# A change to a kernel

A Trainium2 kernel in Tile. Each change is traced through the code before it is run; then its result is given, and at the end why.

## The inputs

From the reference program:

~~~python
D_MODEL = 2048
BATCH = 1
SEQ = 512
DEPTH = 1
GRID_W = 64
MIX_DIM = D_MODEL
CONV_DIM = MIX_DIM // 2
NA_HEADS = 16
NA_HEAD_DIM = 64
NA_DIM = NA_HEADS * NA_HEAD_DIM
CONV_K = 31
WIN_H = 8
WIN_W = 16
IN_COLS = 2 * CONV_DIM + 3 * NA_DIM
D_FF = 5632
FFN_K = 3
EPS = 1e-6
kernel_name = "hybrid_conformer_conv_natten_convffn"
_drawn_inputs = setup_inputs
def setup_inputs(seed: int = 0) -> dict:
    key = jax.random.key(seed)
    ks = jax.random.split(key, 18)
    L = DEPTH
    def nrm(k, shape, scale):
        return jax.random.normal(k, shape, jnp.float32) * scale
    return {
        "x": nrm(ks[0], (BATCH, SEQ, D_MODEL), 1.0),
        "attn_norm_g": 1.0 + nrm(ks[1], (L, D_MODEL), 0.02),
        "w_in": nrm(ks[2], (L, D_MODEL, IN_COLS), D_MODEL ** -0.5),
        "conv_dw_w": nrm(ks[3], (L, CONV_K, CONV_DIM), CONV_K ** -0.5),
        "conv_dw_b": nrm(ks[4], (L, CONV_DIM), 0.02),
        "conv_ln_g": 1.0 + nrm(ks[5], (L, CONV_DIM), 0.02),
        "conv_ln_b": nrm(ks[6], (L, CONV_DIM), 0.02),
        "rpb": nrm(ks[7], (L, NA_HEADS, 2 * WIN_H - 1, 2 * WIN_W - 1), 0.1),
        "conv_out_g": 1.0 + nrm(ks[8], (L, CONV_DIM), 0.02),
        "na_out_g": 1.0 + nrm(ks[9], (L, NA_DIM), 0.02),
        "w_out": nrm(ks[10], (L, MIX_DIM, D_MODEL), MIX_DIM ** -0.5),
        "ffn_norm_g": 1.0 + nrm(ks[11], (L, D_MODEL), 0.02),
        "w_up": nrm(ks[12], (L, D_MODEL, 2 * D_FF), D_MODEL ** -0.5),
        "ffn_dw_w": nrm(ks[13], (L, FFN_K, 2 * D_FF), FFN_K ** -0.5),
        "ffn_dw_b": nrm(ks[14], (L, 2 * D_FF), 0.02),
        "w_down": nrm(ks[15], (L, D_FF, D_MODEL), D_FF ** -0.5),
        "final_norm_g": 1.0 + nrm(ks[16], (D_MODEL,), 0.02),
    }
def setup_inputs(seed=0):
    import zlib
    import numpy as np
    out = dict(_drawn_inputs(seed))
    spreads = {}
    factors = {'conv_dw_b': 2.711,
     'conv_ln_g': 4.234,
     'conv_ln_b': 4.912,
     'conv_out_g': 5.575,
     'na_out_g': 5.259,
     'ffn_norm_g': 5.03,
     'ffn_dw_b': 5.051,
     'final_norm_g': 2.902}
    for name, (base, spread) in spreads.items():
        noise = np.random.default_rng([zlib.crc32(name.encode()), seed]).standard_normal(out[name].shape)
        drawn = base * np.exp(spread * noise) if base else spread * noise
        out[name] = __import__('jax').numpy.asarray(drawn.astype(out[name].dtype))
    for name, factor in factors.items():
        out[name] = (out[name] * factor).astype(out[name].dtype)
    return out
~~~

## The kernel

This version passes the check below.

~~~python
from contextlib import ExitStack, contextmanager
import numpy as np
import concourse.bass as bass
import concourse.tile as tile
from concourse import mybir
from concourse.masks import make_identity
from concourse._compat import with_exitstack
F32 = mybir.dt.float32
F32R = mybir.dt.float32r
AF = mybir.ActivationFunctionType
ALU = mybir.AluOpType
AX = mybir.AxisListType
P = 128
D = 2048
S = 512
GW = 64
CONV = 1024
HEADS = 16
DH = 64
NA = 1024
CK = 31
WH = 8
WW = 16
FF = 5632
EPS = 1e-6
KD = D // P
NC_ = CONV // P
NP_ = HEADS // 2
NF = FF // P
U = 8
PAD = CK // 2
KW = 32
BLK = 16
NB = GW // BLK
KC0 = [0, 8, 24, 32]
H = S // 2
CH = 4
NCH = NF // CH
NT = 79
NR = 7
AHEAD = 3
STAT_AT = 1
TICK = 8
IDLE = 9
NW = 4
NEG = -1.0e30
ORDER = "avaaqaaqavqaaqqqqq"
NORM_AT = 3
RA_AFTER = 6
PCOLS = [("g1", KD), ("dww", NC_ * CK), ("dwb", NC_), ("lng", NC_), ("lnb", NC_), ("cog", NC_),
         ("nag", NC_), ("g2", KD), ("fww", 2 * NF * 3), ("fwb", 2 * NF), ("g3", KD)]
POFF = {}
_o = 0
for _n, _w in PCOLS:
    POFF[_n] = _o
    _o += _w
NPAR = _o
@with_exitstack
def layer(ctx: ExitStack, tc: tile.TileContext, xT, w_in, w_v, w_out, w_up, w_down, par, tab, out):
    nc = tc.nc
    consts = ctx.enter_context(tc.tile_pool(name="consts", bufs=1))
    wpool = ctx.enter_context(tc.tile_pool(name="w", bufs=3))
    tp = ctx.enter_context(tc.tile_pool(name="t", bufs=NT))
    sm = ctx.enter_context(tc.tile_pool(name="sm", bufs=2))
    dram = ctx.enter_context(tc.tile_pool(name="dram", bufs=1, space=bass.MemoryType.DRAM))
    psm = ctx.enter_context(tc.tile_pool(name="psm", bufs=3, space=bass.MemoryType.PSUM))
    psa = ctx.enter_context(tc.tile_pool(name="psa", bufs=1, space=bass.MemoryType.PSUM))
    @contextmanager
    def shifted(by):
        at = tc.cur_priority
        tc.cur_priority = max(at + by, 0)
        yield
        tc.cur_priority = at + (tc.cur_priority - max(at + by, 0))
    def t2(name, dt=F32):
        return tp.tile([P, S], dt, tag="t2k", name=name)
    def t4(shape, name):
        return wpool.tile(shape, F32, tag="raw", name=name, bufs=NR)
    pin = tc.keep_in_program_order
    g1 = consts.tile([P, KD], F32, name="g1")
    pin(nc.scalar.dma_start(g1, par[:, POFF["g1"]:POFF["g1"] + KD]))
    prm = consts.tile([P, NPAR], F32, name="prm")
    def pc(name, i):
        o = POFF[name] + i
        return prm[:, o:o + 1]
    ones = consts.tile([P, P], F32, name="ones")
    nc.vector.memset(ones, 1.0)
    ident = consts.tile([P, P], F32, name="ident")
    make_identity(nc, ident)
    def raw_unit(src, n):
        raw = t4([P, U * P], "raw")
        return raw, nc.sync.dma_start(raw[:, :n], src)
    def parts(raw, n):
        hi = wpool.tile([P, U * P], F32R, tag="whi", name="whi", bufs=NW)
        lo = wpool.tile([P, U * P], F32R, tag="wlo", name="wlo", bufs=NW)
        i = nc.scalar.activation(hi[:, :n], raw[:, :n], AF.Copy)
        j = nc.vector.tensor_sub(lo[:, :n], raw[:, :n], hi[:, :n].bitcast(F32))
        return hi, lo, i, j
    def unit(src, n):
        return parts(raw_unit(src, n)[0], n)[:2]
    def mm3(ps, w, wk, mh, ml, start, stop):
        hi, lo = w[:2]
        a = slice(wk * P, (wk + 1) * P)
        nc.tensor.matmul(ps, hi[:, a], mh, start=start, stop=False)
        nc.tensor.matmul(ps, hi[:, a], ml, start=False, stop=False)
        return nc.tensor.matmul(ps, lo[:, a], mh, start=False, stop=stop)
    steps, asteps = [], []
    def tick(behind):
        for todo in (steps, asteps):
            while todo:
                try:
                    with tc.issue_after(behind.ins):
                        next(todo[0])
                    break
                except StopIteration:
                    todo.pop(0)
    plan, made = [], []
    def weights():
        at = weights.at
        weights.at += 1
        while len(made) < min(at + 1 + AHEAD, len(plan)):
            made.append(plan[len(made)]())
        return made[at]
    weights.at = 0
    def split(src, g, name):
        h, l = t2(name + "h", F32R), t2(name + "l", F32R)
        nc.scalar.activation(h, src, AF.Copy, scale=g)
        nc.vector.scalar_tensor_tensor(l, src, g, h.bitcast(F32), op0=ALU.mult, op1=ALU.subtract)
        return h, l
    def sum_sq(acc, src, first, to=slice(0, S)):
        if first:
            nc.scalar.activation(acc, src, AF.Square)
        else:
            q = t2("sq")[:, to]
            nc.scalar.activation(q, src, AF.Square)
            nc.vector.tensor_add(acc, acc, q)
    def rsqrt_steps(accs, n, name, to=slice(0, S), keep=True, col=None):
        if not isinstance(accs, tuple):
            accs = accs,
        m = (to.stop - to.start) // P
        bank = lambda: (psa.tile([P, 2, S], F32, tag="sc", name="st")[:, 0] if col is None else
                        psa.tile([P, S], F32, tag="po", name="st"))
        ps = bank()
        for i in range(m):
            for acc in accs:
                nc.tensor.matmul(ps[:, i:i + 1], acc[:, to.start + i * P:to.start + (i + 1) * P], ones[:, 0:1],
                                 start=acc is accs[0], stop=acc is accs[-1])
        v, r, y = (sm.tile([P, S // P], F32, tag="rs" + c, name="rs" + c)[:, :m] for c in "vry")
        nc.vector.tensor_scalar(v, ps[:, :m], 1.0 / n, EPS, op0=ALU.mult, op1=ALU.add)
        nc.scalar.activation(r, v, AF.Sqrt)
        nc.vector.reciprocal(r, r)
        nc.vector.scalar_tensor_tensor(y, r, -0.5, r, op0=ALU.mult, op1=ALU.mult)
        nc.vector.tensor_mul(y, y, v)
        nc.vector.scalar_tensor_tensor(y, y, 1.5, r, op0=ALU.add, op1=ALU.mult)
        if col is not None:
            nc.vector.tensor_copy(col, y)
        dg = t2("dg")
        for i in range(m):
            nc.vector.tensor_scalar(dg[:, i * P:(i + 1) * P], ident, y[:, i:i + 1], None, op0=ALU.mult)
        yield
        ps = bank()
        nc.tensor.matmul(ps[:, :m * P], ones, dg[:, :m * P], start=True, stop=True)
        if not keep:
            return ps[:, :m * P]
        res = t2(name)
        nc.scalar.activation(res[:, to], ps[:, :m * P], AF.Copy)
        return res
    def rsqrt_value(g):
        while True:
            try:
                next(g)
            except StopIteration as e:
                return e.value
    xs, x1 = [], []
    acc1 = t2("acc1")
    early = [[], []]
    def piece(u, j, c0, c1):
        if c0 == 0:
            early[j].append((t4([P, U * P], "raw"), wpool.tile([P, U * P], F32R, tag="whi", name="whi", bufs=NW),
                             wpool.tile([P, U * P], F32R, tag="wlo", name="wlo", bufs=NW)))
        n = (NC_, 0)[j]
        raw, hi, lo = (t[:, c0 * P:c1 * P] for t in early[j][u])
        pin(nc.sync.dma_start(raw, w_in[n, :, (u * U + c0) * P:(u * U + c1) * P]))
        pin(nc.scalar.activation(hi, raw, AF.Copy))
        pin(nc.vector.tensor_sub(lo, raw, hi.bitcast(F32)))
    idle = consts.tile([P, 1], F32, name="idle")
    pin(nc.scalar.activation(idle, ones[:, 0:1], AF.Square))
    ps = psa.tile([P, S], F32, tag="po", name="idle")
    for _ in range(IDLE):
        pin(nc.tensor.matmul(ps[:, :P], ones, ones, start=True, stop=True))
    pieces = {k: [(u, j, c0, c1) for j in range(2)]
              for k, u, c0, c1 in ((0, 0, 0, 2), (2, 0, 2, 4), (4, 0, 4, 8), (6, 1, 0, 4), (9, 1, 4, 8))}
    for k in range(KD):
        x1.append(t2("x"))
        last = pin(nc.sync.dma_start(x1[k], xT[k]))
        h, l = t2("xh", F32R), t2("xl", F32R)
        pin(nc.scalar.activation(h, x1[k], AF.Copy, scale=g1[:, k:k + 1]))
        pin(nc.vector.scalar_tensor_tensor(l, x1[k], g1[:, k:k + 1], h.bitcast(F32), op0=ALU.mult, op1=ALU.subtract))
        xs.append((h, l))
        for c in pieces.get(k, ()):
            piece(*c)
    with tc.issue_after(last.ins):
        nc.sync.dma_start(prm, par)
    a_, q_ = iter(range(NC_)), iter(range(NP_))
    v_ = iter(range(2))
    for step in ORDER:
        if step == "v":
            i = next(v_)
            for u in range(KD // 2):
                plan.append(lambda i=i, u=u: unit(w_v[i, u], U * P))
            continue
        i = next(a_ if step == "a" else q_)
        for n in ((NC_ + i, i) if step == "a" else (2 * NC_ + j * NP_ + i for j in range(2))):
            for u in range(KD // U):
                plan.append(lambda n=n, u=u: unit(w_in[n, :, u * U * P:(u + 1) * U * P], U * P))
    del plan[:4]
    for half in range(2):
        for d in range(KD):
            plan.append(lambda half=half, d=d: unit(w_out[half, d], U * P))
    rstd, late = [], []
    rcol = consts.tile([P, S // P], F32, name="rcol")
    def stats1():
        for k in range(KD):
            sum_sq(acc1, x1[k], k == 0)
            if k % 4 == 3:
                yield
        for _ in range(STAT_AT):
            yield
        rstd.append((yield from rsqrt_steps(acc1, D, "rstd1", col=rcol)))
    steps.append(stats1())
    def project(n):
        ps = psm.tile([P, S], F32, tag="mm", name="pj")
        for u in range(KD // U):
            w = weights()
            for k in range(U):
                kk = u * U + k
                m = mm3(ps, w, k, xs[kk][0], xs[kk][1], kk == 0, kk == KD - 1)
                if k % TICK == TICK - 1:
                    tick(m)
            while late and rstd:
                late.pop(0)()
        return ps
    vts = []
    def project_values():
        h = len(vts)
        if h == 0:
            both = psa.tile([P, 2, S], F32, tag="sc", name="pv")
            ps = [both[:, 0], both[:, 1]] + [psm.tile([P, S], F32, tag="mm", name="pv") for _ in range(2)]
        else:
            while late:
                late.pop(0)()
            ps = ([psa.tile([P, S], F32, tag="tr", name="pv", bufs=2)] +
                  [psm.tile([P, S], F32, tag="mm", name="pv") for _ in range(3)])
        for u in range(KD // 2):
            w = weights()
            for c in range(2):
                kk = 2 * u + c
                a = slice(c * S, (c + 1) * S)
                for i in range(S // P):
                    xh, xl = (x[:, i * P:(i + 1) * P] for x in xs[kk])
                    nc.tensor.matmul(ps[i], xh, w[0][:, a], start=kk == 0, stop=False)
                    nc.tensor.matmul(ps[i], xh, w[1][:, a], start=False, stop=False)
                    m = nc.tensor.matmul(ps[i], xl, w[0][:, a], start=False, stop=kk == KD - 1)
                if h == 0:
                    tick(m)
            while late and rstd:
                late.pop(0)()
        vd = dram.tile([S, S], F32, name=f"vd{h}")
        for i in range(S // P):
            t = t2("v")
            nc.scalar.activation(t, ps[i], AF.Copy, scale=rcol[:, i:i + 1])
            nc.sync.dma_start(vd[i * P:(i + 1) * P], t)
        by = vd.rearrange("(r c) d -> r c d", c=GW)
        vt = []
        for b in range(NB):
            for ch in range(2):
                vt.append(t2("vt"))
                for r in range(4):
                    nc.sync.dma_start(vt[-1][r * KW:(r + 1) * KW], by[4 * ch + r, KC0[b]:KC0[b] + KW])
        vts.append(vt)
    def project_first():
        while len(made) < AHEAD:
            made.append(plan[len(made)]())
        both = [psa.tile([P, S], F32, tag="tr", name="pj", bufs=2) for _ in range(2)]
        for kk in range(KD):
            for j in range(2):
                m = mm3(both[j], early[j][kk // U][1:], kk % U, xs[kk][0], xs[kk][1], kk == 0, kk == KD - 1)
            if kk % 4 == 3:
                tick(m)
        return both
    ys, ypair = [], []
    def glu(i):
        pg, pv = project_first() if i == 0 else (project(NC_ + i), project(i))
        late.append(lambda: gated(i, pg, pv))
    def gated(i, pg, pv):
        g = t2("gate")
        nc.vector.tensor_mul(g, pg, rstd[0])
        nc.scalar.activation(g, g, AF.Sigmoid)
        nc.vector.tensor_mul(g, g, rstd[0])
        h = t2("ch")
        nc.vector.tensor_mul(h, pv, g)
        with shifted(600):
            if i % 2 == 0:
                ypair.append(t4([P, 2, S], "y"))
            y = ypair[-1][:, i % 2]
            o = POFF["dww"] + i * CK
            nc.vector.tensor_scalar(y, h, prm[:, o + PAD:o + PAD + 1], pc("dwb", i), op0=ALU.mult, op1=ALU.add)
            for j in range(CK):
                if j != PAD:
                    a, b = max(PAD - j, 0), S + min(PAD - j, 0)
                    nc.vector.scalar_tensor_tensor(y[:, a:b], h[:, a + j - PAD:b + j - PAD], prm[:, o + j:o + j + 1],
                                                   y[:, a:b], op0=ALU.mult, op1=ALU.add)
            ys.append(y)
    ma, ra = [], []
    def group_a():
        yield
        yield
        acc = t2("acc")
        nc.vector.tensor_add(acc, ys[0], ys[1])
        for i in range(2, NC_):
            nc.vector.tensor_add(acc, acc, ys[i])
        yield
        ps = psa.tile([P, 2, S], F32, tag="sc", name="st")[:, 0]
        nc.tensor.matmul(ps, ones, acc, start=True, stop=True)
        mu = t2("mu")
        nc.vector.tensor_scalar(mu, ps, 1.0 / CONV, None, op0=ALU.mult)
        acc = t2("acc")
        for i in range(NC_):
            nc.vector.tensor_sub(ys[i], ys[i], mu)
            sum_sq(acc, ys[i], i == 0)
        yield
        yield
        r = yield from rsqrt_steps(acc, CONV, "rln")
        acc = t2("acc")
        for i in range(NC_):
            nc.vector.tensor_mul(ys[i], ys[i], r)
            nc.scalar.activation(ys[i], ys[i], AF.Silu, scale=pc("lng", i), bias=pc("lnb", i))
            ma.append(split(ys[i], pc("cog", i), "ma"))
        for i in range(NC_):
            sum_sq(acc, ys[i], i == 0)
        for _ in range(RA_AFTER):
            yield
        ra.append((yield from rsqrt_steps(acc, CONV, "ra")))
    aos = []
    acc_na = t2("accna")
    def grid(t, c0, w):
        return t.rearrange("p (r c) -> p r c", c=GW)[:, :, c0:c0 + w]
    def qkv(p):
        got = []
        for j, nm in enumerate("qk"):
            ps = project(2 * NC_ + j * NP_ + p)
            if nm == "q":
                t = t2(nm)
                by = "p (r b c) -> p r b c"
                nc.vector.tensor_mul(t.rearrange("p (b r c) -> p r b c", b=NB, r=WH),
                                     ps.rearrange(by, b=NB, r=WH), rstd[0].rearrange(by, b=NB, r=WH))
            else:
                t = t2(nm)
                nc.vector.tensor_mul(t, ps, rstd[0])
            got.append(t)
        return got
    def attend(p, q, k):
        hps = [slice(j * DH, (j + 1) * DH) for j in range(2)]
        vt = vts[p * 2 // NP_]
        cols = [slice(p % (NP_ // 2) * P + j * DH, p % (NP_ // 2) * P + (j + 1) * DH) for j in range(2)]
        po = psa.tile([P, S], F32, tag="po", name="po")
        soft = []
        def scores(b0):
            both = psa.tile([P, 2, 2, 2 * P], F32, tag="sc", name="sc")
            for i in range(2):
                b = b0 + i
                for j, hp in enumerate(hps):
                    m = nc.tensor.matmul(both[:, j, i, :], q[hp, b * P:(b + 1) * P], grid(k, KC0[b], KW)[hp],
                                         start=True, stop=True)
                    if i or j:
                        pin(m)
            for j in range(2):
                tb = t2("tab").rearrange("p (i k) -> p i k", i=2)
                i = nc.sync.dma_start(tb, tab[2 * p + j][:, b0 // 2:b0 // 2 + 2])
                if p == 0:
                    pin(i)
                s = t2("s").rearrange("p (i k) -> p i k", i=2)
                nc.vector.scalar_tensor_tensor(s, both[:, j], DH ** -0.5, tb, op0=ALU.mult, op1=ALU.add)
                nm = sm.tile([P, 2], F32, tag="nm", name="nm")
                nc.vector.tensor_reduce(nm, s, axis=AX.X, op=ALU.max, negate=True)
                su = sm.tile([P, 2], F32, tag="su", name="su")
                for i in range(2):
                    nc.scalar.activation(s[:, i], s[:, i], AF.Exp, bias=nm[:, i:i + 1], accum_out=su[:, i:i + 1])
                nc.vector.reciprocal(su, su)
                for i in range(2):
                    nc.scalar.activation(s[:, i], s[:, i], AF.Copy, scale=su[:, i:i + 1])
                soft.append(s)
        pts = []
        def turn():
            pts.clear()
            for j in range(2):
                s = soft.pop(0)
                ps = psa.tile([P, 4, P], F32, tag="tr", name="trp", bufs=2)
                for i in range(2):
                    for ch in range(2):
                        m = nc.tensor.transpose(ps[:, 2 * i + ch, :], s[:, i, ch * P:(ch + 1) * P], ident)
                        if i or j or ch:
                            pin(m)
                pt = t2("pt").rearrange("p (c k) -> p c k", c=4)
                nc.scalar.activation(pt, ps, AF.Copy)
                pts.append(pt)
        def values(b0):
            for i in range(2):
                b = b0 + i
                for ch in range(2):
                    for j in (1, 0):
                        hp = hps[j]
                        m = nc.tensor.matmul(grid(po, b * BLK, BLK)[hp], vt[2 * b + ch][:, cols[j]],
                                             pts[j][:, 2 * i + ch, :], start=(ch == 0), stop=(ch == 1))
                        if (i, ch, j) != (0, 0, 1):
                            pin(m)
        scores(0)
        yield
        yield
        turn()
        scores(2)
        yield
        values(0)
        yield
        turn()
        yield
        values(2)
        ao = t2("ao")
        nc.scalar.activation(ao, po, AF.Copy)
        aos.append(ao)
        sum_sq(acc_na, ao, p == 0)
    p, n = -1, 0
    for step in ORDER:
        if step == "v":
            project_values()
            continue
        if step == "a":
            if n < 2:
                with tc.issue_after(last.ins):
                    glu(n)
            else:
                glu(n)
            n += 1
            continue
        p += 1
        steps.append(attend(p, *qkv(p)))
        if p == NORM_AT:
            asteps.append(group_a())
    x2 = []
    for d in range(KD):
        xk = t2("x2")
        nc.sync.dma_start(xk, xT[d])
        x2.append(xk)
    def out_half(m, read):
        for d in range(KD):
            w = weights()
            ps = psm.tile([P, S], F32, tag="mm", name="po2")
            for k in range(U):
                i = mm3(ps, w, k, m[k][0], m[k][1], k == 0, k == U - 1)
            tick(i)
            read(d, ps)
    mb, wait = [], []
    def norm_b():
        r = yield from rsqrt_steps(acc_na, NA, "rna")
        for i in range(NP_):
            nc.vector.tensor_mul(aos[i], aos[i], r)
            mb.append(split(aos[i], pc("nag", i), "mb"))
            if i % 2:
                yield
    def read_a(d, ps):
        wait.append((d, ps))
        while ra and wait:
            d, ps = wait.pop(0)
            t = t2("oa")
            nc.vector.tensor_mul(t, ps, ra[0])
            nc.vector.tensor_add(x2[d], x2[d], t)
    steps.append(norm_b())
    assert len(ma) == NC_
    out_half(ma, read_a)
    assert not steps and not asteps and not wait
    sq2 = [dram.tile([P, S], F32, name=f"sq2{i}") for i in range(2)]
    xd = [dram.tile([P, S], F32, name=f"x2d{d}") for d in range(KD)]
    comb = [[] for _ in range(7)]
    def halves(src, c):
        t = t2("xc", F32R)
        nc.scalar.activation(t[:, :H], src, AF.Copy)
        nc.vector.tensor_sub(t[:, H:], src, t[:, :H].bitcast(F32))
        comb[c].append(t)
    def after(d, ps):
        nc.vector.tensor_add(x2[d], x2[d], ps)
        nc.sync.dma_start(xd[d], x2[d])
        q = t2("sq")
        nc.scalar.activation(q, x2[d], AF.Square)
        if d < 2:
            nc.gpsimd.dma_start(sq2[d], q)
        else:
            nc.gpsimd.dma_start(sq2[d % 2], q, accum_op=ALU.add)
        if d % 2 == 0:
            return
        b = []
        for i in (d - 1, d):
            t = t2("b")
            nc.scalar.activation(t, x2[i], AF.Copy, scale=pc("g2", i))
            b += [t[:, :H], t[:, H:]]
        b11, b12, b21, b22 = b
        t = t2("t")
        t1, t2_ = t[:, :H], t[:, H:]
        nc.vector.tensor_sub(t1, b11, b12)
        nc.vector.scalar_tensor_tensor(t2_, b22, -1.0, t1, op0=ALU.mult, op1=ALU.subtract)
        t = t2("t")
        t3, t4_ = t[:, :H], t[:, H:]
        nc.vector.tensor_sub(t3, b22, b12)
        nc.vector.scalar_tensor_tensor(t4_, t2_, -1.0, b21, op0=ALU.mult, op1=ALU.subtract)
        for c, f in enumerate((t4_, t1, t3, b11, t2_, b21, b22)):
            halves(f, c)
    rstd2 = []
    fwn = consts.tile([P, 3 * NF], F32, name="fwn")
    with tc.issue_after(last.ins):
        nc.vector.tensor_scalar(fwn, prm[:, POFF["fww"] + 3 * NF:POFF["fww"] + 6 * NF], -1.0, None, op0=ALU.mult)
    def stats2():
        acc2, q = t2("acc2"), t2("sq")
        nc.sync.dma_start(acc2, sq2[0])
        nc.sync.dma_start(q, sq2[1])
        yield
        nc.vector.tensor_add(acc2, acc2, q)
        rstd2.append((yield from rsqrt_steps(acc2, D, "rstd2")))
    def factors(f):
        def load(q):
            a[q] = raw_unit(w_up[f, q], U * P)[0]
            return a[q]
        def make(c):
            if c == 0:
                return load(A22)
            if c == 1:
                a["s"] = t4([P, U * P], "ws")
                add(a["s"], load(A21), a[A22])
            elif c == 2:
                add(a[A21], a[A21], load(A11))
                return a[A21]
            elif c == 3:
                return a[A11]
            elif c == 4:
                add(a["s"], a["s"], a[A11])
            elif c == 5:
                return load(A12)
            else:
                add(a["s"], a["s"], a[A12])
            return a["s"]
        a = {}
        return [lambda c=c: parts(make(c), U * P)[:2] for c in range(7)]
    A11, A21, A22, A12 = range(4)
    add = nc.vector.tensor_add
    def down_units(c, i, at):
        n = U // CH
        if not c:
            return ()
        if c < NCH - 1:
            return {3: (4 * i,), 6: (4 * i + n,)}.get(at, ())
        return {(1, 3): (0,), (1, 6): (2,), (2, 3): (4,), (2, 6): (6,), (3, 6): range(8, KD, n)}.get((i, at), ())
    def down_weights(f0, d0):
        return w_down[:, (f0 * KD + d0 * CH) * P:(f0 * KD + d0 * CH + U) * P]
    for c in range(NCH):
        for i in range(CH):
            for at, make in enumerate(factors(c * CH + i)):
                plan.append(make)
                for d0 in down_units(c, i, at):
                    plan.append(lambda c=c, d0=d0: unit(down_weights((c - 1) * CH, d0), U * P))
    out_half(mb, after)
    steps.append(stats2())
    def up(f, between):
        def product(c):
            w = weights()
            ps = (psa.tile([P, S], F32, tag="po", name="pu") if c == 6 else
                  psm.tile([P, S], F32, tag="mm", name="pu"))
            for k in range(U):
                hi, lo = (w[i][:, k * P:(k + 1) * P] for i in range(2))
                m = comb[c][k]
                wide = lambda: nc.tensor.matmul(ps, hi, m, start=k == 0, stop=k == U - 1)
                low = lambda: nc.tensor.matmul(ps[:, H:], lo, m[:, :H], start=False, stop=False)
                if k < U - 1:
                    wide()
                    i = low()
                else:
                    low()
                    i = wide()
            tick(i)
            between(c)
            return ps[:, :H], ps[:, H:]
        def copy(to, ps):
            nc.scalar.activation(to, ps, AF.Copy)
        def pair(name):
            return t2(name).rearrange("p (i t) -> p i t", i=2)
        def both(x):
            return x.unsqueeze(1).broadcast_to([P, 2, H])
        vv, low = pair("vv"), pair("pl")
        for i in range(2):
            m, l = product(i)
            copy(vv[:, i], m)
            copy(low[:, i], l)
        m7, l = product(2)
        add(vv, vv, low)
        low = pair("pl")
        copy(low[:, 0], l)
        m1, l = product(3)
        copy(low[:, 1], l)
        uu, v = pair("uu"), pair("vl")
        u, u2 = uu[:, 0], uu[:, 1]
        add(u2, m7, low[:, 0])
        add(v, vv, both(u2))
        m6, l = product(4)
        add(u, m1, low[:, 1])
        low = pair("pl")
        copy(low[:, 0], l)
        add(u2, u, m6)
        m2, l = product(5)
        add(u2, u2, low[:, 0])
        add(v, v, both(u2))
        add(vv[:, 1], vv[:, 1], u2)
        low, g = pair("pl"), pair("g")
        copy(low[:, 0], l)
        add(g[:, 0], u, m2)
        m3, l = product(6)
        copy(low[:, 1], l)
        add(g[:, 1], vv[:, 1], m3)
        add(g, g, low)
        g, v = (t.rearrange("p i t -> p (i t)") for t in (g, v))
        return g, v
    def up_apart(f, between):
        def product(c):
            w = weights()
            ps = (psa.tile([P, S], F32, tag="po", name="pu") if c == 6 else
                  psm.tile([P, S], F32, tag="mm", name="pu"))[:, :H]
            for k in range(U):
                m = comb[c][k]
                i = mm3(ps, w, k, m[:, :H], m[:, H:], k == 0, k == U - 1)
            tick(i)
            between(c)
            return ps
        vv, v, uu, g = (t2(n).rearrange("p (i t) -> p i t", i=2) for n in ("vv", "vl", "uu", "g"))
        both = lambda x: x.unsqueeze(1).broadcast_to([P, 2, H])
        for i in range(2):
            nc.scalar.activation(vv[:, i], product(i), AF.Copy)
        u, u2 = uu[:, 0], uu[:, 1]
        add(v, vv, both(product(2)))
        nc.scalar.activation(u, product(3), AF.Copy)
        add(u2, u, product(4))
        add(v, v, both(u2))
        add(vv[:, 1], vv[:, 1], u2)
        add(g[:, 0], u, product(5))
        add(g[:, 1], vv[:, 1], product(6))
        return tuple(t.rearrange("p i t -> p (i t)") for t in (g, v))
    def conv3(a, n):
        y = t2("uy")
        o = POFF["fww"] + 3 * n
        w, o = (prm, o) if n < NF else (fwn, o - POFF["fww"] - 3 * NF)
        nc.scalar.activation(y, a, AF.Identity, scale=w[:, o + 1:o + 2], bias=pc("fwb", n))
        nc.vector.scalar_tensor_tensor(y[:, 1:], a[:, :S - 1], w[:, o:o + 1], y[:, 1:], op0=ALU.mult, op1=ALU.add)
        nc.vector.scalar_tensor_tensor(y[:, :S - 1], a[:, 1:], w[:, o + 2:o + 3], y[:, :S - 1],
                                       op0=ALU.mult, op1=ALU.add)
        return y
    def hidden(f, between):
        g, v = (up_apart if f < CH else up)(f, between)
        nc.vector.tensor_mul(g, g, rstd2[0])
        nc.vector.tensor_mul(v, v, rstd2[0])
        g, v = conv3(g, f), conv3(v, NF + f)
        nc.scalar.activation(g, g, AF.Silu)
        nc.vector.tensor_mul(g, g, v)
        return g
    def in_two(g):
        h, l = t2("hh", F32R), t2("hl", F32R)
        nc.scalar.activation(h, g, AF.Copy)
        nc.vector.tensor_sub(l, g, h.bitcast(F32))
        return h, l
    def down(hs, ds, wide=False):
        for d0 in ds:
            w = weights()
            for d in range(d0, d0 + U // CH):
                ps = (psm.tile([P, S], F32, tag="mm", name="pd") if wide and d % 5 > 1 else
                      psa.tile([P, S], F32, tag="tr", name="pd", bufs=2))
                for k in range(CH):
                    mm3(ps, w, (d - d0) * CH + k, *hs[k], k == 0, k == CH - 1)
                t = t2("pdc")
                nc.scalar.activation(t, ps, AF.Copy)
                nc.gpsimd.dma_start(xd[d], t, accum_op=ALU.add)
    pend = None
    for c in range(NCH):
        hs = []
        for i in range(CH):
            last = c == NCH - 1 and i == CH - 1
            hs.append(hidden(c * CH + i, lambda at: None if last else down(pend, down_units(c, i, at))))
        hs = [in_two(h) for h in hs]
        if not last:
            pend = hs
    n = CH
    x2, ws = [], []
    def reload(d):
        x2.append(t2("x2"))
        nc.sync.dma_start(x2[d], xd[d])
    def last_weights(d0):
        raw, _ = raw_unit(down_weights(NF - CH, d0), U * P)
        for i in range(2):
            h, l = t2("dh", F32R), t2("dl", F32R)
            o = slice(i * n * P, (i + 1) * n * P)
            nc.scalar.activation(h, raw[:, o], AF.Copy)
            nc.vector.tensor_sub(l, raw[:, o], h.bitcast(F32))
            ws.append((h, l))
    for d in range(KD // 2):
        reload(d)
    for d in down_units(NCH - 1, CH - 1, 6):
        down(pend, (d,), wide=True)
        last_weights(len(ws))
        last_weights(len(ws))
    for d in range(KD // 2, KD):
        reload(d)
    def finish(d, r, to, apart=False):
        o = t2("fin").rearrange("p (i t) -> p i t", i=2)
        for i in range(2):
            x, g = x2[d + i][:, to], pc("g3", d + i)
            if apart:
                nc.scalar.activation(x, x, AF.Copy, scale=g)
                nc.gpsimd.tensor_mul(o[:, i], x, r)
            else:
                nc.vector.scalar_tensor_tensor(o[:, i], x, g, r, op0=ALU.mult, op1=ALU.mult)
        nc.sync.dma_start(out[d:d + 2, :, to].rearrange("d p t -> p d t"), o)
    def half(to, between):
        acc = t2("acc3")
        for d in range(KD):
            ps = psm.tile([P, S], F32, tag="mm", name="pd")[:, to]
            for k in range(n):
                mm3(ps, ws[d], k, hs[k][0][:, to], hs[k][1][:, to], k == 0, k == n - 1)
            nc.vector.tensor_add(x2[d][:, to], x2[d][:, to], ps)
            if d < KD - 1:
                sum_sq(acc[:, to], x2[d][:, to], d == 0, to=to)
            else:
                q = t2("sq")
                nc.scalar.activation(q[:, to], x2[d][:, to], AF.Square)
            between(d)
        return rsqrt_steps((acc, q), D, "rstd3", to=to, keep=False)
    h0, h1 = slice(0, H), slice(H, S)
    stats, todo = half(h0, lambda d: None), list(range(0, KD, 2))
    r0 = []
    def first_half(d):
        if d == 0:
            next(stats)
        elif d == 2:
            try:
                next(stats)
            except StopIteration as e:
                r0.append(e.value)
        elif d > 2 and d % 5 != 4 and todo:
            finish(todo.pop(0), r0[0], h0)
    r = rsqrt_value(half(h1, first_half))
    assert not todo
    rb = t2("rb")[:, h1]
    nc.scalar.activation(rb, r, AF.Copy)
    for d in range(0, KD, 2):
        apart = d in (2, 8)
        finish(d, rb if apart else r, h1, apart)
def _cols(a):
    return np.asarray(a).reshape(-1, P).T
def _units(w):
    k, n = w.shape
    return w.reshape(k // P, P, n // P, P).transpose(2, 1, 0, 3).reshape(n // P, P, k)
def kernel(**inputs):
    import concourse.bacc as bacc
    from concourse.bass_utils import run_bass_kernel_spmd
    a = {n: np.asarray(v) for n, v in inputs.items()}
    xT = np.ascontiguousarray(a["x"][0].T).reshape(KD, P, S)
    w_in = np.ascontiguousarray(_units(a["w_in"][0][:, :2 * CONV + 2 * NA]))
    wv = a["w_in"][0][:, 2 * CONV + 2 * NA:].reshape(KD // 2, 2, P, 2, S)
    w_v = np.ascontiguousarray(wv.transpose(3, 0, 2, 1, 4).reshape(2, KD // 2, P, 2 * S))
    wo = a["w_out"][0]
    w_out = np.stack([_units(wo[:CONV]), _units(wo[CONV:])])
    w_up = _units(a["w_up"][0])
    wd = a["w_down"][0]
    w_down = np.concatenate([_units(wd[f * P:(f + CH) * P]).transpose(1, 0, 2).reshape(P, -1)
                             for f in range(0, NF, CH)], axis=1)
    wu = w_up.reshape(2, NF, P, KD // 2, 2, P).transpose(1, 0, 4, 2, 3, 5).reshape(NF, 4, P, U * P)
    w_up = np.ascontiguousarray(wu[:, [0, 2, 3, 1]])
    par = np.concatenate([
        _cols(a["attn_norm_g"][0]),
        a["conv_dw_w"][0].T.reshape(NC_, P, CK).transpose(1, 0, 2).reshape(P, -1),
        _cols(a["conv_dw_b"][0]), _cols(a["conv_ln_g"][0]), _cols(a["conv_ln_b"][0]),
        _cols(a["conv_out_g"][0]), _cols(a["na_out_g"][0]), _cols(a["ffn_norm_g"][0]),
        a["ffn_dw_w"][0].T.reshape(2 * NF, P, 3).transpose(1, 0, 2).reshape(P, -1),
        _cols(a["ffn_dw_b"][0]), _cols(a["final_norm_g"])], axis=1)
    rpb = a["rpb"][0]
    qr, qc = np.divmod(np.arange(P), BLK)
    kr, kc = np.divmod(np.arange(2 * P), KW)
    tab = np.full((HEADS, 3, P, 2 * P), NEG, rpb.dtype)
    for kind, b in ((0, 0), (1, 1), (2, 3)):
        c = b * BLK + qc[:, None]
        k = KC0[b] + kc[None, :]
        start = np.clip(c - WW // 2, 0, GW - WW)
        q_, k_ = np.nonzero((k >= start) & (k < start + WW))
        tab[:, kind, q_, k_] = rpb[:, kr[k_] - qr[q_] + WH - 1, (k - c)[q_, k_] + WW - 1]
    tab = np.ascontiguousarray(tab.transpose(0, 2, 1, 3))
    arrays = {"xT": xT, "w_in": w_in, "w_v": w_v, "w_out": w_out, "w_up": w_up, "w_down": w_down,
              "par": np.ascontiguousarray(par), "tab": tab}
    nc = bacc.Bacc("TRN2", target_bir_lowering=False, num_devices=1, dynamic_dma_scratch_size=1024)
    args = [nc.dram_tensor(f"in_{n}", v.shape, mybir.dt.from_np(v.dtype), kind="ExternalInput").ap()
            for n, v in arrays.items()]
    out = nc.dram_tensor("out_T", (KD, P, S), F32, kind="ExternalOutput").ap()
    with tile.TileContext(nc) as tc:
        layer(tc, *args, out)
    r = run_bass_kernel_spmd(nc, [{f"in_{n}": v for n, v in arrays.items()}], core_ids=[0])
    return np.asarray(r.results[0]["out_T"]).reshape(D, S).T[None]
~~~

## The check

Each version is built for the chip and then run in the instruction-level simulator with its race detector on. The run must end, and the outputs must be finite and agree with the reference within bounds. A version can fail by a data race, a semaphore race, a deadlock, NaN or inf, wrong values, a read of memory that it has not written, or a refusal by the build. The simulator fills memory that was never written with NaN and refuses most reads of bytes that still belong to an earlier tile. Tile gives a tile its slot at its first write; tiles of one tag take their slots in the order in which the code first writes them, while other ready work may be reordered; a deadlock over slots is found when the kernel is built.

## Change 1, to the kernel above

~~~diff
--- before.py
+++ after.py
@@ -44,9 +44,10 @@
 IDLE = 9
 NW = 4
 NEG = -1.0e30
-ORDER = "avaaqaaqavqaaqqqqq"
+ORDER = "avaaqaaqaavqaqqqqq"
 NORM_AT = 3
-RA_AFTER = 6
+PART = 2
+RA_AFTER = 1
 PCOLS = [("g1", KD), ("dww", NC_ * CK), ("dwb", NC_), ("lng", NC_), ("lnb", NC_), ("cog", NC_),
          ("nag", NC_), ("g2", KD), ("fww", 2 * NF * 3), ("fwb", 2 * NF), ("g3", KD)]
 POFF = {}
@@ -327,7 +328,8 @@
         for i in range(NC_):
             nc.vector.tensor_sub(ys[i], ys[i], mu)
             sum_sq(acc, ys[i], i == 0)
-        yield
+            if i % PART == PART - 1:
+                yield
         yield
         r = yield from rsqrt_steps(acc, CONV, "rln")
         acc = t2("acc")
@@ -335,8 +337,12 @@
             nc.vector.tensor_mul(ys[i], ys[i], r)
             nc.scalar.activation(ys[i], ys[i], AF.Silu, scale=pc("lng", i), bias=pc("lnb", i))
             ma.append(split(ys[i], pc("cog", i), "ma"))
+            if i % PART == PART - 1:
+                yield
         for i in range(NC_):
             sum_sq(acc, ys[i], i == 0)
+            if i % PART == PART - 1:
+                yield
         for _ in range(RA_AFTER):
             yield
         ra.append((yield from rsqrt_steps(acc, CONV, "ra")))
~~~

### Trace

1. The hunks, in order.
 - `ORDER` moves one `a` ahead of the second `v`. This touches weight plan order, `late`, psm `mm` and psa `tr`.
 - `PART = 2` is new, and `RA_AFTER` goes from 6 to 1. This changes the trips before `ra` is filled.
 - In `group_a`, the first of two bare yields becomes a yield every second `i` in the subtract loop. The other yield stays.
 - Yields every second `i` are added in the Silu/split loop and in the last `sum_sq` loop. No shape, bank or tag is altered.

2. `ORDER`: does it still hold the right counts? By index, `a` is at 0,2,3,5,6,8,9,12 (8), `v` at 1,10, and `q` at 4,7,11,13,14,15,16,17 (8). Both the plan and the main loop walk the same string, so `weights()` stays aligned. The second `v` precedes p=4 (index 14), the first reader of `vts[1]`. This closes.

3. Does `late` overfill psm around 8,9,10? `glu(5)` at index 9 projects twice. After its first unit, `while late and rstd` runs `gated(4)`, so three `mm` tiles are held at most. At the `v`, `while late: late.pop(0)()` reads pair 5 before the four value banks are written. This closes, as at indices 2,3.

4. Are all eight `ys` present when `group_a` sums them? `glu(7)` is at index 12, and its `gated` runs inside the projection at index 13. `group_a` is appended after that `qkv(3)`. This closes.

5. Tick supply after `asteps.append(group_a())`: a project has two units, each with one tick (`k % TICK == TICK - 1`, 8 of 8). A `q` step therefore gives 4 ticks, and indices 14..17 give 16. `out_half(ma, read_a)` gives one per `d`, so ticks 17..32 belong to d=0..15.

6. Trips of `group_a`, one `next` per tick:
 - 1 and 2 are bare, and 3 forms the sum.
 - 4,5,6,7: mean, then subtract pairs (i=1,3,5,7).
 - 8: the remaining bare yield.
 - 9: first part of `rsqrt_steps`.
 - 10,11,12,13: `r`, then the Silu pairs. `ma` has 8 entries at 13.
 - 14,15,16,17: `sum_sq` pairs.
 - 18: the single `RA_AFTER` yield.
 - 19: first part of the second `rsqrt_steps`.
 - 20: its last part, then `ra.append`.
 That makes 19 yields, with the end at the 20th call. Before the change the count was 3 + 2 + 1 + 6 + 1 = 13 yields, ending at tick 14, before `out_half` began.

7. Do the asserts hold? `assert len(ma) == NC_` comes after tick 16, with `ma` full at 13. For `steps`, a finished attend shares its tick with the next one. Attends 3..7 end at 6, 11, 16, 21, 26. `norm_b` starts at 26 and ends at 31. `not steps and not asteps` holds at 32, and `wait` empties once `ra` exists. The asserts close.

8. What holds psm while `ra` is empty? `out_half` takes `ps = psm.tile([P, S], F32, tag="mm", name="po2")` per `d`, and the pool has `bufs=3`. `read_a` does `wait.append((d, ps))` and reads only `while ra and wait`.
 - d=0, tick 17: `ra` empty, one bank held.
 - d=1, tick 18: two held.
 - d=2, tick 19: `ra` still empty, three held, none read.
 - d=3: 24 matmuls into a fourth `mm` tile come first; then tick 20 fills `ra`, and `read_a` reads d=0.

9. Can the reads for d=0 be scheduled ahead of d=3's matmuls? `nc.vector.tensor_mul(t, ps, ra[0])` needs `ra[0]`, the copy of `nc.tensor.matmul(ps[:, :m * P], ones, dg[:, :m * P], ...)`. That matmul is traced in tick 20 under `tc.issue_after(behind.ins)`, where `behind` is d=3's last matmul, on the same engine. It must follow d=3. The cycle is: d=3's first matmul needs d=0's slot; that slot needs the multiply by `ra[0]`; `ra[0]` needs the tick-20 matmul; and that matmul is held behind d=3. Reordering cannot open it, because the edge is explicit. With 2 KiB per `[P, S]` tile, each is one full bank, so no sharing helps either.

10. Remaining place: the Silu-stage `acc = t2("acc")` is named before the loop and first written at trip 14 by `sum_sq(..., i == 0)` with Square. It is read only afterwards. `r` is merely held over four trips. No unwritten read arises.

11. Weighing: order, weight alignment, values and asserts close. The one fault is the late `ra`: four partial products wait on three psm slots, one trip too many, on every schedule. The forecast is a slot deadlock found at build.

Verdict before the run: it deadlocks (chance of passing: 3 in 100).

### Result

The version deadlocked.

~~~text
DeadlockException: Deadlock detected!
Tile po2_4194 (needed by I-4195, InstMatmult from kernel.py::104) is waiting for a slot of tag 'mm' of pool 'psm' (bufs=3); all of that tag's slots are held by po2_4025, po2_4062, po2_4136.
Tile whi_4251 (needed by I-4253, InstActivation from kernel.py::96) is waiting for a slot of tag 'whi' (without tag= or offset=, a tile's tag is its name) of pool 'w' (bufs=4); all of that tag's slots are held by whi_4021, whi_4058, whi_4132, whi_4190.
Tile raw_4641 (needed by I-4642, InstDMACopy from kernel.py::92) is waiting for a slot of tag 'raw' (without tag= or offset=, a tile's tag is its name) of pool 'w' (bufs=7); all of that tag's slots are held by raw_4249, raw_4326, raw_4360, raw_4437, raw_4479, raw_4527, raw_4593.
If the tiles on a line above must be live at the same time, raise bufs= for their tag or give some of them another tag.
  line 809, in kernel: with tile.TileContext(nc) as tc:
~~~

## Trying a fix

Steps 8 and 9 found this: po2_4194 is d=3's bank, and po2_4025, po2_4062 and po2_4136 are d=0, 1 and 2 in `psm`. The `raw` and `whi` lines are weights queued behind. `ra` must come one tick sooner; dropping the idle `RA_AFTER` trip keeps every split.

~~~diff
--- before.py
+++ after.py
@@ -48,5 +48,5 @@
 NORM_AT = 3
 PART = 2
-RA_AFTER = 1
+RA_AFTER = 0
 PCOLS = [("g1", KD), ("dww", NC_ * CK), ("dwb", NC_), ("lng", NC_), ("lnb", NC_), ("cog", NC_),
          ("nag", NC_), ("g2", KD), ("fww", 2 * NF * 3), ("fwb", 2 * NF), ("g3", KD)]
~~~

With 18 yields, `group_a` ends at tick 19, behind d=2's matmuls. `read_a` then frees all three `mm` banks before d=3 asks for one. The single `sc` bank is used at ticks 18 and 19, between the score tiles of ticks 18 and 21, so it is free in time. No tile is added. The margin is exactly three banks; a second fault in the reordered `v` step is the remaining risk, and looks small. Chance of passing: 90 in 100.

The patched version passed the check.

The run confirms that one trip fewer opens the cycle, with the splits and the new `ORDER` kept; the patched version was not run on a chip. The patch cures the fault for the check. It gives up the last `RA_AFTER` trip, the idle tick between the square sums and their statistics. Dropping the bare `yield` before `rsqrt_steps(acc, CONV, "rln")` would save one trip as well; that was not tried. What the try calls the single `sc` bank is one slot of two banks, since a `[P, 2, S]` float32 tile takes 4 KiB in each partition; its ticks are right.

## Why change 1 failed

The rule comes from the code and the message: a slot is free only after all accessors of its tile, here the reader included, and `read_a` issues no reader before `ra` exists. A tick's TensorE work stands behind the matmul it follows, so `ra` has to come by the tick of the last product that still finds a slot. Before the change it came ahead of `out_half`, so no product stayed in `wait`.

On a chip. The build stops while the instructions are being ordered, so no program exists and nothing reaches a chip.

The trace in hindsight. The forecast was right and by the real cause. Steps 6, 8 and 9 decided it, and their counts recompute exactly.

Step 3 is false where it says "`glu(5)` at index 9" and "`gated(4)`". The `a` entries stand at 0, 2, 3, 5, 6, 8, 9, 12, so index 9 is `glu(6)` and it runs `gated(5)`. Its "pair 5" at the `v` is pair 6. The bank count there still holds.

The patched version keeps the new `ORDER` and passes, so what steps 2 to 4 conclude about it stands. No second fault showed.

To carry over. When yields are added to a generator advanced by ticks, count its calls up to the append that a consumer waits for. Compare that with the ticks that come before the consumer's first tile that finds no free slot of its tag, and check whether `issue_after` ties the late work behind the blocked instruction.
